# A change to a kernel

A Trainium2 kernel in Tile. Each change is traced through the code before it is run; then its result is given, and at the end why.

## The inputs

From the reference program:

~~~python
D_MODEL = 1024
BATCH = 1
SEQ = 256
DEPTH = 2
HEAD_DIM = 64
A_HEADS = D_MODEL // HEAD_DIM
A_CONFIGS = ((128, 1), (512, 4), (2048, 16))
N_A_GROUPS = len(A_CONFIGS)
B_Q_HEADS = D_MODEL // HEAD_DIM
B_KV_HEADS = 2
B_GROUP = B_Q_HEADS // B_KV_HEADS
B_WINDOW = 128
BLOCK = 128
D_FF = 2816
N_EXPERTS = 8
TOP_K = 2
D_EXPERT = 3584
PLE_DIM = 256
ROPE_THETA = 10000.0
EPS = 1e-6
NEG_INF = -1e30
N_A_LAYERS = (DEPTH + 1) // 2
N_B_LAYERS = DEPTH // 2
N_DENSE = (DEPTH + 1) // 2
N_MOE = DEPTH // 2
kernel_name = "yoco_dilated_swa_sink_moe_ple"
_drawn_inputs = setup_inputs
def setup_inputs(seed: int = 0) -> dict:
    key = jax.random.key(seed)
    ks = iter(jax.random.split(key, 32))
    f32 = jnp.float32
    def w(shape, fan_in):
        return jax.random.normal(next(ks), shape, f32) * (fan_in ** -0.5)
    def gain(shape):
        return 1.0 + 0.05 * jax.random.normal(next(ks), shape, f32)
    qkv_cols = N_A_GROUPS * 3 * A_HEADS * HEAD_DIM
    return {
        "x": jax.random.normal(next(ks), (BATCH, SEQ, D_MODEL), f32),
        "p": jax.random.normal(next(ks), (DEPTH, BATCH, SEQ, PLE_DIM), f32),
        "attn_norm": gain((DEPTH, D_MODEL)),
        "ffn_norm": gain((DEPTH, D_MODEL)),
        "a_w_qkv": w((N_A_LAYERS, D_MODEL, qkv_cols), D_MODEL),
        "a_w_o": w((N_A_LAYERS, A_HEADS * HEAD_DIM, D_MODEL), A_HEADS * HEAD_DIM),
        "kv_norm": gain((D_MODEL,)),
        "kv_w": w((D_MODEL, 2 * B_KV_HEADS * HEAD_DIM), D_MODEL),
        "b_w_q": w((N_B_LAYERS, D_MODEL, B_Q_HEADS * HEAD_DIM), D_MODEL),
        "b_sinks": jax.random.normal(next(ks), (N_B_LAYERS, B_Q_HEADS), f32),
        "b_w_o": w((N_B_LAYERS, B_Q_HEADS * HEAD_DIM, D_MODEL), B_Q_HEADS * HEAD_DIM),
        "dense_w1": w((N_DENSE, D_MODEL, D_FF), D_MODEL),
        "dense_w3": w((N_DENSE, D_MODEL, D_FF), D_MODEL),
        "dense_w2": w((N_DENSE, D_FF, D_MODEL), D_FF),
        "moe_router": w((N_MOE, D_MODEL, N_EXPERTS), D_MODEL),
        "moe_w1": w((N_MOE, N_EXPERTS, D_MODEL, D_EXPERT), D_MODEL),
        "moe_w3": w((N_MOE, N_EXPERTS, D_MODEL, D_EXPERT), D_MODEL),
        "moe_w2": w((N_MOE, N_EXPERTS, D_EXPERT, D_MODEL), D_EXPERT),
        "ple_norm": gain((DEPTH, D_MODEL)),
        "ple_w_gate": w((DEPTH, D_MODEL, D_MODEL), D_MODEL),
        "ple_w_proj": w((DEPTH, PLE_DIM, D_MODEL), PLE_DIM),
        "final_norm": gain((D_MODEL,)),
    }
def setup_inputs(seed=0):
    import zlib
    import numpy as np
    out = dict(_drawn_inputs(seed))
    spreads = {}
    factors = {'kv_norm': 2.892, 'b_sinks': 2.8, 'ple_norm': 2.959}
    for name, (base, spread) in spreads.items():
        noise = np.random.default_rng([zlib.crc32(name.encode()), seed]).standard_normal(out[name].shape)
        drawn = base * np.exp(spread * noise) if base else spread * noise
        out[name] = __import__('jax').numpy.asarray(drawn.astype(out[name].dtype))
    for name, factor in factors.items():
        out[name] = (out[name] * factor).astype(out[name].dtype)
    return out
~~~

## The kernel

This version passes the check below. Parts that the changes do not touch are left out, as marked.

~~~python
from contextlib import ExitStack
from heapq import heappop, heappush
import numpy as np
import concourse.bass as bass
import concourse.tile as tile
from concourse import mybir
from concourse._compat import with_exitstack
F32 = mybir.dt.float32
F32R = mybir.dt.float32r
BF16 = mybir.dt.bfloat16
I32 = mybir.dt.int32
AF = mybir.ActivationFunctionType
OP = mybir.AluOpType
AX = mybir.AxisListType
PSUM = bass.MemoryType.PSUM
D = 1024
S = 256
NB = 2
DC = 8
HD = 64
EPS = 1e-6
NEG = -1e30
# ... lines 23 to 36 stand in the diff
    def __init__(self):
        self.now = 0.0
        self.queue = {}
        self.ready = {}
        self.heap = []
        self.n = 0
    @staticmethod
    def span(ap):
        lo = ap.offset % ap.ap[0][0]
        return lo, lo + 1 + sum(step * (n - 1) for step, n in ap.ap[1:])
    def due(self, *aps):
        t = 0.0
        for ap in aps:
            a, b = self.span(ap)
            for (lo, hi), v in self.ready.get(ap.tensor.name, {}).items():
                if lo < b and a < hi:
                    t = max(t, v)
        return t
    def put(self, ap, t):
        a, b = self.span(ap)
        old = self.ready.get(ap.tensor.name, {})
        self.ready[ap.tensor.name] = {k: v for k, v in old.items() if k[0] < a or b < k[1]}
        self.ready[ap.tensor.name][a, b] = t
    def run(self, engine, ns, aps):
        t = max(self.now, self.queue.get(engine, 0.0), self.due(*aps)) + ns
        self.queue[engine] = t
        self.put(aps[0], t + 130.0)
        return t + 130.0
    def run_pe(self, ns, aps, due=None):
        self.now = max(self.now, self.due(*aps[1:]) if due is None else due) + ns
        self.put(aps[0], self.now + 190.0)
    def spawn(self, gen, t=0.0):
        self.n += 1
        heappush(self.heap, (max(self.now, t), self.n, gen))
    def start(self, gen):
        try:
            self.spawn(gen, next(gen))
        except StopIteration:
            pass
    def step(self):
        t, _, gen = heappop(self.heap)
        self.now = max(self.now, t)
        self.start(gen)
    def upto(self, t):
        while self.heap and self.heap[0][0] <= max(self.now, t):
            self.step()
    def until(self, cond):
        while not cond():
            self.step()
    def drain(self):
        while self.heap:
            self.step()
class Timed:
    def __init__(self, flow, name, engine, cost):
        self.flow = flow
        self.name = name
        self.engine = engine
        self.cost = cost
    def __getattr__(self, op):
        f = getattr(self.engine, op)
        def call(*a, **k):
            f(*a, **k)
            aps = [v for v in (*a, *k.values()) if isinstance(v, bass.AP)]
            n = max(v.free_size() for v in aps)
            self.flow.run(self.name, self.cost(op, n, aps, k), aps)
        return call
def vec_cost(op, n, aps, k):
    if op in ("tensor_scalar", "scalar_tensor_tensor"):
        return 130.0 + n / 0.96
    return 70.0 + n / 0.96
# ... lines 107 to 119 stand in the diff
        self.part = None
        self.specs = []
        self.loaded = 0
        self.conv = 0
        self.used = 0
        self.raw = {}
# ... lines 126 to 134 stand in the diff
        ts = self.times[lo.tensor.name]
        return ts[c * len(ts) // lo.shape[1]]
    def add(self, src, gain=None):
        self.specs.append((src, gain))
    def more(self, pool, n, tag, after, until=1 << 30):
        self.pools.append((pool, n, tag, until, [after] * n))
    def buffer(self, i):
        pool, n, tag, _, turns = min((p for p in self.pools if i < p[3]), key=lambda p: p[4][-p[1]])
        turns.append(i)
# ... lines 144 to 154 stand in the diff
        return turns[-n] < low
    def load(self, upto):
        dma = self.nc.sync.dma_start
        while self.loaded < min(upto, len(self.specs)):
            src, gain = self.specs[self.loaded]
            t, before = self.buffer(self.loaded)
            c, n = src.shape[1], int(np.prod(src.shape[2:]))
            if len(src.shape) == 3:
                dma(t[:, :c * n].rearrange("p (c n) -> p c n", c=c), src)
            else:
                v = t[:, :c * n].rearrange("p (c t n) -> p c t n", c=c, t=src.shape[2])
                for k in range(src.shape[2]):
# ... lines 167 to 181 stand in the diff
            self.part = [t, hi, lo, c, n, 0, self.pieces if gain is None else c, gain]
        t, hi, lo, c, n, j, k, gain = self.part
        m = c * n
        q = slice(m * j // k, m * (j + 1) // k)
        if gain is None:
            self.act.activation(hi[:, q], t[:, q], AF.Copy)
            self.vec.tensor_tensor(lo[:, q], t[:, q], hi[:, q].bitcast(F32), op=OP.subtract)
        else:
            g = gain[:, j:j + 1]
            self.act.activation(hi[:, q], t[:, q], AF.Copy, scale=g)
            self.vec.scalar_tensor_tensor(lo[:, q], t[:, q], g, hi[:, q].bitcast(F32), op0=OP.mult, op1=OP.subtract)
        self.times.setdefault(lo.tensor.name, []).append(self.flow.due(lo))
        self.part[5] += 1
        if j + 1 == k:
            self.ready[i] = (hi[:, :m].rearrange("p (c n) -> p c n", c=c),
# ... lines 197 to 203 stand in the diff
        while self.conv < upto and self.room(low):
            t = max(f.queue.get("act", 0.0), f.queue.get("vec", 0.0))
            if t > f.now + self.slack:
                yield t - self.slack + 1.0
            else:
                self.piece()
                yield f.now + 1.0
    def fill(self, n):
        for _ in range(n):
            if self.room(self.used):
                self.piece()
    def next(self, held=0):
# ... lines 216 to 222 left out
class Parts:
    def __init__(self, tiles, need=None):
        self.h, self.l = tiles
        self.need = need or (lambda c: None)
@with_exitstack
def trunk(ctx, tc, x, p, attn_norm, ffn_norm, a_w_qkv, a_w_o, kv_norm, kv_w, b_w_q, b_sinks,
# ... lines 229 to 232 left out
    flow = Flow()
    scal = Timed(flow, "act", nc.scalar, act_cost)
    act = scal.activation
    vec = Timed(flow, "vec", nc.vector, vec_cost)
    def mm(dst, lhsT, rhs, due=None, **kw):
        nc.tensor.matmul(dst, lhsT, rhs, **kw)
        n = rhs.free_size()
        flow.run_pe(max(107.0, n / 2.37) if rhs.dtype == F32R else max(215.0, n / 0.6), [dst, lhsT, rhs], due)
    def tr(dst, src):
        nc.tensor.transpose(dst, src, ident)
        flow.run_pe(109.0, [dst, src])
    def pool(name, bufs, stack=ctx, **kw):
        return stack.enter_context(tc.tile_pool(name=name, bufs=bufs, reuse_waits="tile", **kw))
    consts = pool("consts", 1)
    small = pool("small", 4)
# ... lines 248 to 257 stand in the diff
    def add_square(s, w, gain=None):
# ... lines 259 to 267 stand in the diff
                for w in (w1, w3):
                    for r in range(0, D, nr):
                        s.add(rows(w, r, nr, f0, fn))
            if prev is not None:
                pw, p0, pn = prev
# ... lines 273 to 288 stand in the diff
            for h in range(2):
                st.add(wq[:, 4 * h:4 * h + 4, g, :, hp, :])
    add_square(st, a_w_o[0])
    add_ffn(st, dense_seq())
    st.add(rows(ple_w_proj[0], 0, 256, 0, D))
    add_square(st, ple_w_gate[0], gcol[:, 2, :])
    st.add(rows(kv_w, 0, 1024, 0, 256), gcol[:, 3, :])
    for j in range(4):
# ... lines 297 to 307 stand in the diff
    for tb in range(NB):
        nc.sync.dma_start(xt[tb], x[0, 128 * tb:128 * (tb + 1), :])
        flow.put(xt[tb], (4100.0, 7300.0)[tb])
        if tb == 0:
            nc.scalar.dma_start(ident, mats[0])
            st.load(1)
# ... lines 314 to 318 left out
    def acc():
        return psA.tile([128, 512], F32, name="acc", tag="acc")
    def scr():
        return psB.tile([128, 512], F32, name="scr", tag="scr")
# ... lines 323 to 329 left out
    def half(n):
        return slice(512 * n, 512 * (n + 1))
    def flat(t):
        return t.rearrange("p c s -> p (c s)")
    def split(*parts):
        for hi, lo, src in parts:
            act(hi, src, AF.Copy)
        for hi, lo, src in parts:
            vec.tensor_tensor(lo, src, hi.bitcast(F32), op=OP.subtract)
    def hl_tiles(pl, shape, name, **kw):
        return tuple(pl.tile(shape, F32R, name=name + s, tag=name + s, **kw) for s in "hl")
    def transposes(h, k):
        t = scr()
        for c in range(k):
            tr(t[:, 128 * c:128 * (c + 1)], h[:, 128 * c:128 * (c + 1)])
        return t
    def turn(h, dst, c0, k):
        t = transposes(h, k)
        split((dst[0][:, c0:c0 + k, :], dst[1][:, c0:c0 + k, :],
               t[:, :128 * k].rearrange("p (c n) -> p c n", c=k)))
    def prod(dst, xs, c0, w, n0, n, start, stop, a=0, b=None):
# ... lines 351 to 359 left out
    class Norm:
        def __init__(self, gain=None, div=1, after=None):
            self.gain = gain
            self.div = div
            self.after = after
            self.ready = set()
            self.dst = {}
            self.ss = {}
            self.r = {}
        def half(self, tb, n):
            if n == 0:
                self.ss[tb] = small.tile([128, 8], F32, name="ss", tag="ss")
                self.r[tb] = self.ss[tb][:, 3:4]
                self.dst[tb] = hl_tiles(xtpool, [128, DC, 128], f"xT{tb}")
            flow.start(self.run(tb, n))
# ... lines 375 to 401 left out
        def get(self, tb):
            def need(c):
                flow.until(lambda: (tb, c // 4) in self.ready)
            need(0)
            return Parts(self.dst[tb], need)
    def square(get, done, late=False, fine=False):
# ... lines 408 to 410 left out
        accs = [[scr() if tb == 1 and (late and c0 or c0 > 512) else acc() for c0, _ in cuts[tb]] for tb in range(NB)]
        for k in range(2):
            w = []
            for tb in range(NB):
                for a, b in [(0, 3), (3, 4)] if late and (k, tb) == (1, 0) else [(0, 4)]:
                    for (c0, cn), ps in zip(cuts[tb], accs[tb]):
# ... lines 417 to 420 left out
                        if k == 1 and b == 4:
                            done(tb, slice(c0, c0 + cn), ps[:, :cn])
    def adder(nxt):
        def done(tb, cols, ps):
            v = xt[tb][:, cols]
            vec.tensor_tensor(v, v, ps, op=OP.add)
            nxt.half(tb, cols.start // 512)
        return done
# ... lines 429 to 437 stand in the diff
    rtab = [consts.tile([128, 2, HD], F32, name=f"rtab{tb}") for tb in range(NB)]
    def rope_tables(tb, r):
        vec.tensor_scalar(rtab[tb], ropet[:, tb], r, None, op0=OP.mult)
    def do_rope(dst, src, tb, nh, tmp):
        s4 = src.rearrange("p (h t d) -> p h t d", h=nh, t=2)
# ... lines 443 to 450 left out
        vec.tensor_tensor(dst, dst, tmp, op=OP.add)
# ... lines 452 to 457 left out
        for tb, (a, b) in enumerate(((0, 128), (128, 384))):
# ... lines 459 to 463 left out
        s = aw.tile([128, 384], F32, name="PT", tag="PT", bufs=4)
        act(s, t[:, :384], AF.Copy)
        return s
    def pv(o_ps, pts, V, first, last):
        for i in range(2):
            mm(o_ps[64 * i:64 * (i + 1), 0:256], V(i, 0), pts[i][:, 0:256], start=first, stop=False,
               skip_group_check=True)
        for i in range(2):
            mm(o_ps[64 * i:64 * (i + 1), 128:256], V(i, 1), pts[i][:, 256:384], start=False, stop=last,
               skip_group_check=True)
# ... lines 474 to 476 left out
    for tb in range(NB):
# ... lines 478 to 519 left out
        for tb in range(NB):
# ... lines 521 to 529 left out
        for tb in range(NB):
# ... lines 531 to 544 left out
        P = Pair()
        P.V = []
        P.Sm = [(aw.tile([128, 3, 128], F32, name="SmA", tag=f"SmA{i}"),
                 aw.tile([128, 3, 256], F32, name="SmB", tag=f"SmB{i}")) for i in range(2)]
        P.stat = small.tile([128, 32], F32, name="stat", tag="stat")
        P.mx = P.stat[:, 0:12].rearrange("p (i t g) -> p i t g", i=2, t=2)
# ... lines 551 to 569 left out
        ss = []
        for tb, (h1, h3) in enumerate(ps):
            s = pl.tile([128, 512], F32, name="sil", tag=f"sil{tb}")
# ... lines 573 to 579 left out
        for tb, s in enumerate(ss):
# ... lines 581 to 585 left out
        h1 = [scr() for _ in range(nt)]
# ... lines 587 to 605 left out
    def ffn_y(accs, hT, fn, start, stop, done=None):
        flow.until(lambda: len(hT) == len(accs))
        nk = fn * D // (128 * st.width)
        kc = fn // 128 // nk
        ws = [None] * nk
        for tb in range(len(hT)):
            for k in range(nk):
                if tb == 0:
                    ws[k] = st.next(k)
                for n in range(2):
                    last = k == nk - 1
# ... lines 617 to 621 left out
        for tb in range(NB):
# ... lines 623 to 628 left out
        for tb in range(NB):
# ... lines 630 to 633 left out
    def ple_proj(ppp, pTs):
        pps = []
        w = st.next()
        for tb in range(NB):
            pp = ppp.tile([128, D], F32, name="pp", tag=f"pp{tb}", bufs=1)
            for n in range(2):
                t = scr()
                prod(t, pTs[tb], 0, w, 512 * n, 512, True, True)
                act(pp[:, half(n)], t, AF.Copy, scale=0.5)
            pps.append(pp)
        return pps
    def gated(pl, pps, nrm, nxt):
        def done(tb, cols, ps):
            g = pl.tile([128, 512], F32, name="gate", tag="gate", bufs=2)[:, :cols.stop - cols.start]
            act(g, ps, AF.Tanh, scale=nrm.r[tb])
            vec.scalar_tensor_tensor(g, g, 1.0, pps[tb][:, cols], op0=OP.add, op1=OP.mult)
# ... lines 650 to 655 stand in the diff
    tri = rt.tile([128, 128], F32, name="tri")
    ones = rt.tile([128, 128], F32, name="ones")
    iota = rt.tile([128, 128], F32, name="iota")
    less = rt.tile([128, 64], F32, name="less")
    rw = rt.tile([128, DC, NE], F32, name="rw")
    for i, v in ((2, ple_norm[0]), (3, kv_norm), (4, attn_norm[1])):
        gain(i, v)
    l1s = ExitStack()
# ... lines 664 to 674 left out
    with ExitStack() as es:
        fw = pool("fw", 2, es)
        yacc = [[acc() for n in range(2)] for tb in range(NB)]
        prev = None
        for i, (_, fn) in enumerate(dense_chunks):
            res = []
# ... lines 681 to 683 left out
            prev = (res, fn)
# ... lines 685 to 691 left out
    if True:
# ... lines 693 to 784 left out
        for j in range(4):
            pq = [acc() for tb in range(NB)]
            u = quad(j, pq)
            for tb in range(NB):
                if j == 0:
                    xs = n_l1.get(tb)
# ... lines 791 to 795 left out
                xs = n_l1.get(tb)
# ... lines 797 to 803 left out
        a4 = rt.tile([128, NB, NE, NE], F32, name="a4")
        rank = rt.tile([128, NB, NE], F32, name="rank")
        sel = rt.tile([128, NB, NE], F32, name="sel")
        posm = rt.tile([128, NB, NE], F32, name="posm")
        gates = rt.tile([128, NB, NE], F32, name="gates")
        rstat = rt.tile([128, 8], F32, name="rstat")
        cnt = rt.tile([128, 8], I32, name="cnt")
        g16 = "p t e -> p (t e)"
# ... lines 812 to 825 stand in the diff
                yield flow.due(h)
                if self.logits is None:
                    self.logits = acc()
# ... lines 829 to 840 stand in the diff
                       start=n == 0 and c == 0, stop=n == 1 and c == 3, skip_group_check=True)
# ... lines 842 to 848 stand in the diff
                    vec.tensor_copy(lg[:, tb], self.logits[:, NE * tb:NE * (tb + 1)])
                    vec.tensor_tensor(d4[:, tb], lg[:, tb, None, :].to_broadcast([128, NE, NE]),
                                      lg[:, tb, :, None].to_broadcast([128, NE, NE]), op=OP.subtract)
                    a = a4[:, tb].rearrange(f64)
                    d = d4[:, tb].rearrange(f64)
                    vec.scalar_tensor_tensor(a, d, 0.0, less, op0=OP.is_equal, op1=OP.mult)
# ... lines 855 to 873 stand in the diff
        add1 = adder(n_f1)
        htok = None
        def last(tb, cols, ps):
            nonlocal htok
            if htok is None:
                l1s.close()
                htok = pool("htok", 4, gst, side="right")
            if (tb, cols.start) == (1, 512):
# ... lines 882 to 971 stand in the diff
        while 0 not in n_f1.chosen:
            yield flow.now + 100.0
        yield flow.due(sel)
        ps = acc()
        mm(ps[:, 0:8], tri, sel[:, 0], start=True, stop=False, skip_group_check=True)
        mm(ps[:, 8:16], ones, sel[:, 0], start=False, stop=False, skip_group_check=True)
        mm(ps[:, 16:24], ones, sel[:, 0], start=False, stop=False, skip_group_check=True)
        while 1 not in n_f1.chosen:
# ... lines 980 to 998 stand in the diff
        yield flow.due(gates)
        vec.tensor_tensor(gates, gates, sel, op=OP.mult)
# ... lines 1001 to 1065 stand in the diff
        if cols.start == 0:
            fin.append((small.tile([128, 8], F32, name="ss", tag="ss"), plw.tile([128, D], F32, name="h", tag=f"h{tb}")))
        flow.start(finish_run(tb, cols, *fin[tb]))
    def finish_run(tb, cols, ss, h):
        v = xt[tb][:, cols]
        yield flow.due(v)
        k = cols.start // 256
        act(junk[:, :cols.stop - cols.start], v, AF.Square, scale=1 / 32.0, accum_out=ss[:, k:k + 1])
# ... lines 1074 to 1080 left out
        if cols.stop % 512 == 0:
            vec.tensor_tensor(h[:, half(n)], xt[tb][:, half(n)], g_out[:, half(n)], op=OP.mult)
        if cols.stop < D:
            return
        yield flow.due(ms) + 700.0
        act(h[:, half(0)], h[:, half(0)], AF.Copy, scale=r)
        vec.tensor_scalar(h[:, half(1)], h[:, half(1)], r, None, op0=OP.mult)
        for n in range(2):
            nc.sync.dma_start(out[0, 128 * tb:128 * (tb + 1), half(n)], h[:, half(n)])
# ... lines 1090 to 1096 stand in the diff
    inv = (1.0 / (10000.0 ** (np.arange(HD // 2, dtype=np.float32) / (HD // 2)))).astype(np.float32)
    ang = pos[:, None] * inv[None, :]
    c, s = np.cos(ang), np.sin(ang)
    rope = np.stack([np.concatenate([c, c], 1), np.concatenate([-s, s], 1)], 1).astype(np.float32)
    rope = np.ascontiguousarray(rope.reshape(NB, 128, 2, HD).transpose(1, 0, 2, 3))
# ... lines 1102 to 1116 left out
    return dict(masks=masks, rope=rope, mats=mats, lessm=lessm)
# ... lines 1118 to 1135 left out
~~~

## The check

Each version is built for the chip and then run in the instruction-level simulator with its race detector on. The run must end, and the outputs must be finite and agree with the reference within bounds. A version can fail by a data race, a semaphore race, a deadlock, NaN or inf, wrong values, a read of memory that it has not written, or a refusal by the build. The simulator fills memory that was never written with NaN and refuses most reads of bytes that still belong to an earlier tile. Tile gives a tile its slot at its first write; tiles of one tag take their slots in the order in which the code first writes them, while other ready work may be reordered; a deadlock over slots is found when the kernel is built.

## Change 1, to the kernel above

~~~diff
--- before.py
+++ after.py
@@ -23,14 +23,16 @@
 FD = 2816
 FE = 3584
 NE = 8
-CAP = 128
+CAP = 96
+NG = CAP // 32
 BIG = 512.0
 NRAW = 5
-NRAWX = 5
-PLE_AT = 4
+NMA = 2
+NMB = 10
+PLE_AT = 2
 GY = 300.0
-WARM = {(1, 1): 12}
-WARM2 = 4
+WARM = {(1, 1): 3}
+WARM2 = 1
 NHL = 3
 AHEAD = ((1500, 2), (4000, 2), (4000, 2), (3000, 2), (2500, 2), (0, 4), (2500, 2), (3000, 4))
 class Flow:
@@ -107,13 +109,12 @@
 def act_cost(op, n, aps, k):
     return 95.0 + n / 1.2 + (95.0 if "accum_out" in k else 0.0)
 class Stream:
-    def __init__(self, nc, act, vec, flow, rawp, hlp, look, width):
+    def __init__(self, nc, act, vec, flow, rawp, look, width, nraw=NRAW):
         self.nc = nc
         self.act = act
         self.vec = vec
         self.flow = flow
         self.hls = []
-        self.more_split(hlp, NHL)
         self.look = look
         self.width = width
         self.phase(0)
@@ -126,9 +127,9 @@
         self.ready = {}
         self.times = {}
         self.dma = 3000.0
-        self.done = []
+        self.done = {}
         self.pools = []
-        self.more(rawp, NRAW, "raw", -1)
+        self.more(rawp, nraw, "raw", -1)
     def phase(self, i):
         self.slack, self.pieces = AHEAD[i]
     def due(self, lo, c):
@@ -144,11 +145,15 @@
         return pool.tile([128, self.width], F32, name=tag, tag=tag), turns[-1 - n]
     def more_split(self, pool, n, until=1 << 30):
         self.hls.append((pool, n, until, [-1] * n))
+    def skip_raw(self):
+        while self.conv < len(self.specs) and isinstance(self.specs[self.conv][1], str):
+            self.conv += 1
     def split_buffer(self, i):
         return min((p for p in self.hls if i < p[2]), key=lambda p: p[3][-p[1]])
     def room(self, low):
         if self.part is not None:
             return True
+        self.skip_raw()
         if self.conv == len(self.specs):
             return False
         _, n, _, turns = self.split_buffer(self.conv)
@@ -167,15 +172,35 @@
                     dma(v[:, :, k, :], src[:, :, k, :])
             self.raw[self.loaded] = (t, c, n, before, gain)
             self.loaded += 1
+    def landed(self, t, n, before):
+        self.dma = max(self.dma, self.done.get(before, 0.0)) + n * 1.32
+        self.flow.put(t, self.dma + 950.0)
+    def ahead_raw(self, low):
+        for i in range(low):
+            self.done.setdefault(i, self.flow.now)
+        while self.loaded < len(self.specs):
+            _, n, _, _, turns = min((p for p in self.pools if self.loaded < p[3]), key=lambda p: p[4][-p[1]])
+            if turns[-n] >= low:
+                break
+            self.load(self.loaded + 1)
+    def next_raw(self, held=0):
+        i = self.used
+        self.ahead_raw(i - held)
+        self.load(i + 1)
+        t, c, n, before, _ = self.raw.pop(i)
+        self.landed(t, c * n, before)
+        self.used += 1
+        self.skip_raw()
+        if self.conv < self.loaded:
+            self.flow.start(self.ahead(self.loaded, i - held))
+        return t[:, :c * n].rearrange("p (c n) -> p c n", c=c)
     def piece(self):
+        self.skip_raw()
         i = self.conv
         if self.part is None:
             self.load(i + 1)
             t, c, n, before, gain = self.raw.pop(i)
-            if 0 <= before < len(self.done):
-                self.dma = max(self.dma, self.done[before])
-            self.dma += c * n * 1.4225
-            self.flow.put(t, self.dma + 950.0)
+            self.landed(t, c * n, before)
             pool, _, _, turns = self.split_buffer(i)
             turns.append(i)
             hi, lo = (pool.tile([128, self.width], F32R, name=k, tag=k) for k in ("whi", "wlo"))
@@ -197,7 +222,8 @@
                              lo[:, :m].rearrange("p (c n) -> p c n", c=c))
             self.part = None
             self.conv += 1
-            self.done.append(self.flow.due(lo))
+            self.skip_raw()
+            self.done[i] = self.flow.due(lo)
     def ahead(self, upto, low):
         f = self.flow
         yield f.now + 1.0
@@ -248,10 +274,12 @@
     banks = ExitStack()
     psA = pool("psA", 4, banks, space=PSUM)
     psB = pool("psB", 4, banks, space=PSUM)
+    rt = pool("rt", 1)
     rawp = pool("rawp", NRAW)
-    hlp = pool("hlp", NHL)
-    xtpool = pool("xT", 2)
-    st = Stream(nc, scal, vec, flow, rawp, hlp, 3, 2048)
+    early = ExitStack()
+    hlp = pool("hlp", NHL, early)
+    xtpool = pool("xT", 2, early)
+    st = Stream(nc, scal, vec, flow, rawp, 3, 2048)
     gcol = consts.tile([128, 6, DC], F32, name="gcol")
     def rows(w, r0, nr, c0, ncol):
         return w[r0:r0 + nr, c0:c0 + ncol].rearrange("(c p) n -> p c n", p=128)
@@ -259,9 +287,9 @@
         for k in range(2):
             for n in range(2):
                 s.add(rows(w, 512 * k, 512, 512 * n, 512), None if gain is None else gain[:, 4 * k:4 * k + 4])
-    def add_ffn(s, seq, at=None, extra=None):
+    def add_ffn(s, seq):
         prev = None
-        for j, item in enumerate(list(seq) + [None]):
+        for item in list(seq) + [None]:
             if item is not None:
                 w1, w3, w2, f0, fn = item
                 nr = s.width * 128 // fn
@@ -273,16 +301,33 @@
                 nr = s.width * 128 // D
                 for r in range(0, pn, nr):
                     s.add(rows(pw, p0 + r, nr, 0, D))
-            if j == at:
-                s.add(extra)
             if item is not None:
                 prev = (w2, f0, fn)
+    def add_moe(s, seq, at=None, extra=None):
+        prev = None
+        where = 0
+        for j, item in enumerate(list(seq) + [None]):
+            if item is not None:
+                e, f0, fn = item
+                nr = s.width * 128 // fn
+                for r in range(0, D, nr):
+                    for w in (moe_w1, moe_w3):
+                        s.add(rows(w[0, e], r, nr, f0, fn), "raw")
+            if j == at:
+                s.add(extra, "raw")
+                where = len(s.specs)
+            if prev is not None:
+                e, f0, fn = prev
+                for r in range(0, fn, s.width * 128 // D):
+                    s.add(rows(moe_w2[0, e], f0 + r, s.width * 128 // D, 0, D), "raw")
+            prev = item
+        return where
     dense_chunks = [(0, 256)] + [(256 + 512 * i, 512) for i in range(5)]
-    moe_chunks = [(512 * i, 512) for i in range(7)]
+    moe_chunks = [(0, 1024), (1024, 1024), (2048, 1024), (3072, 512)]
+    def moe_seq(es):
+        return [(e, f0, fn) for e in es for f0, fn in moe_chunks]
     def dense_seq():
         return [(dense_w1[0], dense_w3[0], dense_w2[0], f0, fn) for f0, fn in dense_chunks]
-    def moe_seq(e):
-        return [(moe_w1[0, e], moe_w3[0, e], moe_w2[0, e], f0, fn) for f0, fn in moe_chunks]
     wq = a_w_qkv[0].rearrange("(c p) (g t h n) -> p c g t h n", p=128, g=3, t=3, h=8)
     for hp in range(8):
         for g in range(3):
@@ -297,11 +342,8 @@
         st.add(rows(b_w_q[0], 0, 1024, 256 * j, 256), gcol[:, 4, :])
     add_square(st, b_w_o[0])
     moe0 = len(st.specs)
-    add_ffn(st, [c for e in range(0, 4) for c in moe_seq(e)])
-    half_tiles = len(st.specs)
-    add_ffn(st, [c for e in range(4, NE) for c in moe_seq(e)],
-            3 * len(moe_chunks) + PLE_AT, rows(ple_w_proj[1], 0, 256, 0, D))
-    moe_tiles = len(st.specs)
+    add_moe(st, moe_seq(range(0, 4)))
+    moe_cut = add_moe(st, moe_seq(range(4, NE)), (NE - 5) * len(moe_chunks) + PLE_AT, rows(ple_w_proj[1], 0, 256, 0, D))
     add_square(st, ple_w_gate[1], gcol[:, 5, :])
     xt = [consts.tile([128, D], F32, name=f"x{tb}") for tb in range(NB)]
     ident = consts.tile([128, 128], F32, name="ident")
@@ -429,9 +471,8 @@
     gst = ExitStack()
     g_a0 = gain(0, attn_norm[0])
     nc.gpsimd.dma_start(ropet, rope)
-    rt = pool("rt", 1)
-    hls = ExitStack()
-    st.more_split(pool("hlx", 1, hls), 1, moe0)
+    st.more_split(hlp, NHL, moe0)
+    st.more_split(pool("hlx", 1, early), 1, moe0)
     at0 = ExitStack()
     aw = pool("aw", 2, at0)
     mk = pool("mk", 1, at0)
@@ -650,6 +691,7 @@
             vec.tensor_tensor(xt[tb][:, cols], xt[tb][:, cols], g, op=OP.add)
             nxt(tb, cols)
         return done
+    xnp = pool("xn", 1, side="right")
     htpool = pool("hT", 1, gst, side="right")
     g_f1 = bcast(ffn_norm[1], D, htpool, "gain")
     gain(5, ple_norm[1])
@@ -812,14 +854,21 @@
         f64 = "p e j -> p (e j)"
         def warm(n):
             t = scr()
-            v = flat(n_f1.dst[0][0])
+            v = n_f1.h0[0]
             for _ in range(n):
-                mm(t, v[:, :128], v[:, :512], start=True, stop=True)
+                mm(t, v[:, :128], v, start=True, stop=True)
         class TokenNorm(Norm):
             def __init__(self, g):
                 super().__init__(g)
                 self.chosen = set()
                 self.logits = None
+                self.h0 = {}
+                self.xn = [xnp.tile([128, D], F32, name=f"xn{tb}") for tb in range(NB)]
+            def half(self, tb, n):
+                if n == 0:
+                    self.ss[tb] = small.tile([128, 8], F32, name="ss", tag="ss")
+                    self.r[tb] = self.ss[tb][:, 3:4]
+                flow.start(self.run(tb, n))
             def run(self, tb, n):
                 h = htok.tile([128, 512], F32, name="h", tag="h")
                 vec.tensor_tensor(h, xt[tb][:, half(n)], self.gain[:, half(n)], op=OP.mult)
@@ -829,12 +878,9 @@
                 t = transposes(h, 4)
                 hT = htpool.tile([128, 512], F32, name="hT", tag="hT")
                 act(hT, t, AF.Copy)
-                hi = flat(self.dst[tb][0])
                 self.square(tb, n)
                 if n == 1:
                     self.factor(tb)
-                if (tb, n) == (1, 1):
-                    st.fill(1)
                 yield flow.due(hT)
                 for c in range(4):
                     mm(self.logits[:, NE * tb:NE * (tb + 1)], hT[:, 128 * c:128 * (c + 1)], rw[:, 4 * n + c, :],
@@ -842,7 +888,6 @@
                 if (tb, n) in WARM:
                     warm(WARM[tb, n])
                 if n == 0:
-                    self.h0 = getattr(self, "h0", {})
                     self.h0[tb] = h
                 else:
                     r = self.r[tb]
@@ -855,19 +900,9 @@
                     vec.scalar_tensor_tensor(a, d, 0.0, a, op0=OP.is_gt, op1=OP.add)
                     vec.tensor_reduce(rank[:, tb], a4[:, tb], axis=AX.X, op=OP.add)
                     vec.tensor_scalar(sel[:, tb], rank[:, tb], 1.5, None, op0=OP.is_lt)
-                    if tb == 1:
-                        st.fill(3)
                     for k, hk in ((0, self.h0[tb]), (1, h)):
-                        act(hi[:, half(k)], hk, AF.Copy, scale=r)
+                        act(self.xn[tb][:, half(k)], hk, AF.Copy, scale=r)
                     self.chosen.add(tb)
-                    self.h1 = getattr(self, "h1", {})
-                    self.h1[tb] = h
-            def low(self, k):
-                for tb in range(NB):
-                    hi, lo = flat(self.dst[tb][0]), flat(self.dst[tb][1])
-                    hk = (self.h0, self.h1)[k][tb]
-                    vec.scalar_tensor_tensor(lo[:, half(k)], hk, self.r[tb], hi[:, half(k)].bitcast(F32),
-                                             op0=OP.mult, op1=OP.subtract)
         n_f1 = TokenNorm(g_f1)
         flow.until(lambda: oT)
         st.phase(4)
@@ -882,90 +917,160 @@
                 st.phase(5)
             add1(tb, cols, ps)
         square(lambda tb: oT[tb], last, True)
-    hls.close()
-    st.more(pool("rawx", NRAWX), NRAWX, "rawx", moe0 - 2)
-    ybuf = [flat(t) for t in hl_tiles(xtpool, [128, DC, 128], "xT0")]
-    xbuf = hl_tiles(xtpool, [128, DC, CAP], "xT1")
+    early.close()
     selp = pool("sel", 2)
-    raws = ExitStack()
-    def more_raw(after, until):
-        st.more(pool("rawy", 1, raws), 1, "rawy", after, until)
-    more_raw(moe0 - 2, half_tiles)
+    st.more(pool("mwa", NMA), NMA, "mwa", moe0 - 2)
+    mws = ExitStack()
+    st.more(pool("mwb", NMB, mws), NMB, "mwb", moe0 - 2, moe_cut)
+    psH = psY = moep = None
+    def mm32(bank, j, xs, w, start, stop):
+        dst = bank[32 * j:32 * (j + 1), :w.free_size()]
+        nc.tensor.matmul(dst, xs, w, start=start, stop=stop)
+        flow.run_pe(w.free_size() / 2.4, [dst, xs, w])
     class Expert:
-        def __init__(self, e, fixed=None):
+        def __init__(self, e):
             self.e = e
-            self.P, self.PT = fixed or [selp.tile([128, NB, CAP], F32R, name=k, tag=k) for k in ("P", "PT")]
+            self.P = selp.tile([128, NB, CAP], F32, name="P", tag="P")
+            self.PT = selp.tile([128, NB, 128], F32R, name="PT", tag="PT")
+            self.x = selp.tile([128, DC, CAP], F32, name="xb", tag="xb")
+            self.ready = set()
             for tb in range(NB):
-                vec.tensor_scalar(self.P[:, tb, :], iota, posm[:, tb, e:e + 1], None, op0=OP.is_equal)
-            self.ready = set()
-            self.x = Parts(xbuf, lambda c: flow.until(lambda: c // 4 in self.ready))
+                vec.tensor_scalar(self.P[:, tb, :], iota[:, :CAP], posm[:, tb, e:e + 1], None, op0=OP.is_equal)
         def gather(self):
-            for part, q in ((0, 0), (0, 1), (1, 0), (1, 1)) if self.e == 0 else ((0, 0), (1, 0), (0, 1), (1, 1)):
+            for q in range(2):
                 t = scr()
                 for c in range(4):
                     for tb in range(NB):
-                        mm(t[:, 128 * c:128 * (c + 1)], n_f1.dst[tb][part][:, 4 * q + c, :], self.P[:, tb, :],
-                           start=tb == 0, stop=tb == 1)
-                act(flat(xbuf[part][:, 4 * q:4 * q + 4, :]), t, AF.Copy)
-                if part == 1:
-                    self.ready.add(q)
+                        mm(t[:, CAP * c:CAP * (c + 1)], n_f1.xn[tb][:, 128 * (4 * q + c):128 * (4 * q + c + 1)],
+                           self.P[:, tb, :], start=tb == 0, stop=tb == 1)
+                act(flat(self.x[:, 4 * q:4 * q + 4, :]), t[:, :4 * CAP], AF.Copy)
+                self.ready.add(q)
                 yield flow.now + GY
             t = scr()
             for tb in range(NB):
-                tr(t[:, 128 * tb:128 * (tb + 1)], self.P[:, tb, :].bitcast(F32))
-            vec.tensor_copy(flat(self.PT), t[:, :256])
-        def combine(self, nxt):
+                tr(t[:CAP, 128 * tb:128 * (tb + 1)], self.P[:, tb, :])
+            vec.tensor_copy(flat(self.PT[:CAP]), t[:CAP, :256])
+        def need(self, c):
+            flow.until(lambda: c // 4 in self.ready)
+        def combine(self, Y, nxt):
+            y = [moep.tile([128, 512], F32, name="ysum", tag=f"y{n}", bufs=1) for n in range(2)]
+            hi, lo = (moep.tile([128, D], F32R, name=k, tag=k, bufs=1) for k in ("yh", "yl"))
+            for n in range(2):
+                act(y[n][:CAP], Y[n][:CAP], AF.Copy)
+            for n in range(2):
+                for g, (bank, j) in enumerate((((1, 3), (2, 2), (2, 3)), ((0, 3), (2, 0), (2, 1)))[n]):
+                    v = y[n][32 * g:32 * (g + 1)]
+                    vec.tensor_tensor(v, v, Y[bank][32 * j:32 * (j + 1)], op=OP.add)
+                act(hi[:CAP, half(n)], y[n][:CAP], AF.Copy)
+                vec.tensor_tensor(lo[:CAP, half(n)], y[n][:CAP], hi[:CAP, half(n)].bitcast(F32), op=OP.subtract)
+            yield flow.due(lo)
             for tb in range(NB):
                 for n in range(2):
                     t = scr()
-                    mm(t, self.PT[:, tb, :], ybuf[0][:, half(n)], start=True, stop=False)
-                    mm(t, self.PT[:, tb, :], ybuf[1][:, half(n)], start=False, stop=True)
+                    mm(t, self.PT[:CAP, tb, :], hi[:CAP, half(n)], start=True, stop=False)
+                    mm(t, self.PT[:CAP, tb, :], lo[:CAP, half(n)], start=False, stop=True)
                     v = xt[tb][:, half(n)]
                     vec.scalar_tensor_tensor(v, t, gates[:, tb, self.e:self.e + 1], v, op0=OP.mult, op1=OP.add)
                     if nxt is not None:
                         nxt(tb, n)
                     else:
                         yield flow.now + 900.0
-    def experts(which, first=None, fixed=None, nxt=None, then={}):
+    def hidden(E, fn, res):
+        H = [psH.tile([128, 512], F32, name=f"H{i}", tag=f"H{i}") for i in range(3)]
+        n = fn // 2
+        kc = st.width // fn
+        for k0 in range(0, DC, kc):
+            w = [st.next_raw(i) for i in range(2)]
+            for c in range(kc):
+                k = k0 + c
+                E.need(k)
+                x = [E.x[:, k, 32 * g:32 * (g + 1)] for g in range(NG)]
+                a, b = ([v[:, c, n * i:n * (i + 1)] for v in w] for i in range(2))
+                flow.upto(max(flow.due(x[0]), flow.due(a[0])))
+                go = dict(start=k == 0, stop=k == DC - 1)
+                for i in range(2):
+                    for g in range(NG):
+                        mm32(H[i], g, x[g], a[i], **go)
+                    mm32(H[i], 3, x[0], b[i], **go)
+                for i in range(2):
+                    for g in (1, 2):
+                        mm32(H[2], 2 * i + g - 1, x[g], b[i], **go)
+        flow.start(hidden_tail(H, n, res))
+    def hidden_tail(H, n, res):
+        sa = moep.tile([128, 512], F32, name="sa", tag="sa", bufs=1)
+        sb = moep.tile([128, 512], F32, name="sb", tag="sb", bufs=1)
+        act(sa[:, :n], H[0][:, :n], AF.Silu)
+        act(sb[:64, :n], H[2][:64, :n], AF.Silu)
+        vec.tensor_tensor(sa[:, :n], sa[:, :n], H[1][:, :n], op=OP.mult)
+        vec.tensor_tensor(sb[:64, :n], sb[:64, :n], H[2][64:128, :n], op=OP.mult)
+        out = []
+        for v, m in ((sa, 128), (sb, 64)):
+            yield flow.due(v)
+            t = scr()
+            for i in range(n // 128):
+                nc.tensor.transpose(t[:, m * i:m * (i + 1)], v[:m, 128 * i:128 * (i + 1)], ident[:m, :m])
+                flow.run_pe(109.0, [t, v])
+            hT = moep.tile([128, 512], F32, name="hT", tag=f"hT{m}")
+            (act if m == 128 else vec.tensor_copy)(*[hT[:, :m * n // 128], t[:, :m * n // 128]] + [AF.Copy] * (m == 128))
+            out.append(hT[:, :m * n // 128].rearrange("p (i m) -> p i m", m=m))
+        res.append(out)
+    def output(Y, res, fn, first, last):
+        flow.until(lambda: res)
+        ha, hb = res[0]
+        m = fn // 256
+        nb = st.width // D
+        for i in range(2 * m):
+            if i % nb == 0:
+                w = st.next_raw()
+            x = [ha[:, i, 32 * g:32 * (g + 1)] for g in range(NG)] if i < m else \
+                [ha[:, i - m, 96:128]] + [hb[:, i - m, 32 * g:32 * (g + 1)] for g in range(2)]
+            a, b = (w[:, i % nb, half(n)] for n in range(2))
+            flow.upto(max(flow.due(x[0]), flow.due(x[2]), flow.due(a)))
+            go = dict(start=first and i < 2, stop=last and i >= 2 * m - 2)
+            if i % 2 == 0:
+                for g in range(NG):
+                    mm32(Y[0], g, x[g], a, **go)
+                mm32(Y[0], 3, x[0], b, **go)
+                for g in (1, 2):
+                    mm32(Y[2], g - 1, x[g], b, **go)
+            else:
+                for g in (1, 2):
+                    mm32(Y[2], g + 1, x[g], a, **go)
+                for g in range(NG):
+                    mm32(Y[1], g, x[g], b, **go)
+                mm32(Y[1], 3, x[0], a, **go)
+    def experts(which, first=None, nxt=None, then={}, ahead=True):
         E = {} if first is None else {first.e: first}
         nf = len(moe_chunks)
-        ahead = fixed is None
         def begin(e):
             if e not in E:
-                E[e] = Expert(e, fixed)
+                E[e] = Expert(e)
             flow.spawn(E[e].gather())
-        def products(e, res, f, accs):
-            def done(tb, cols, ps):
-                split((ybuf[0][:, cols], ybuf[1][:, cols], ps))
-            ffn_y([accs], res, 512, f == 0, f == nf - 1, done)
+        def products(e, res, f, Y):
+            output(Y, res, moe_chunks[f][1], f == 0, f == nf - 1)
             if f == nf - 1:
-                last = e == which[-1]
-                if last and nxt is not None:
-                    st.phase(7)
-                flow.spawn(E[e].combine(nxt if last else None), flow.due(*ybuf))
+                flow.start(E[e].combine(Y, nxt if e == which[-1] else None))
         prev = None
         for e in which:
             if e == which[0] and first is None or not ahead:
                 begin(e)
-            accs = [acc(), acc()]
+            Y = [psY.tile([128, 512], F32, name=f"Y{i}", tag=f"Y{i}") for i in range(3)]
             for f, (f0, fn) in enumerate(moe_chunks):
                 res = []
-                ffn_h(lambda tb: E[e].x, 1, fn, moep, None, res)
-                if ahead and f == nf - 1 and e != which[-1]:
+                hidden(E[e], fn, res)
+                if (e, f) in then:
+                    then[e, f]()
+                if not ahead:
+                    products(e, res, f, Y)
+                    continue
+                if f == nf - 2 and e != which[-1]:
                     begin(e + 1)
                 if prev is not None:
                     products(*prev)
-                prev = (e, res, f, accs)
-                if not ahead:
-                    products(*prev)
-                    prev = None
-                if (e, f) in then:
-                    then[e, f]()
-                if ahead and f == 2 and e != which[-1]:
-                    E[e + 1] = Expert(e + 1)
+                prev = (e, res, f, Y)
             if not ahead:
                 flow.drain()
-        if prev is not None:
+        if ahead:
             products(*prev)
         flow.drain()
     def route():
@@ -980,19 +1085,16 @@
             yield flow.now + 100.0
         yield flow.due(sel)
         mm(ps[:, 8:16], tri, sel[:, 1], start=False, stop=False, skip_group_check=True)
+        mm(ps[:, 16:24], ones, sel[:, 1], start=False, stop=True, skip_group_check=True)
         vec.scalar_tensor_tensor(posm.rearrange(g16), sel.rearrange(g16), -BIG, ps[:, 0:16], op0=OP.mult, op1=OP.add)
         if WARM2:
             warm(WARM2)
         first.append(Expert(0))
-        for k in range(2):
-            n_f1.low(k)
-        st.fill(4)
+        vec.tensor_reduce(rstat[:, 0:1], ps[:, 16:24], axis=AX.X, op=OP.max)
         yield from first[0].gather()
-        mm(ps[:, 16:24], ones, sel[:, 1], start=False, stop=True, skip_group_check=True)
+        vec.tensor_copy(cnt[:, 0:1], rstat[:, 0:1])
         for tb in range(NB):
             vec.tensor_scalar(lg[:, tb], lg[:, tb], n_f1.r[tb], None, op0=OP.mult)
-        vec.tensor_reduce(rstat[:, 0:1], ps[:, 16:24], axis=AX.X, op=OP.max)
-        vec.tensor_copy(cnt[:, 0:1], rstat[:, 0:1])
         vec.tensor_reduce(rstat[:, 1:3], lg, axis=AX.X, op=OP.max)
         vec.tensor_tensor(gates, lg, rstat[:, 1:3][:, :, None].to_broadcast([128, NB, NE]), op=OP.subtract)
         act(gates, gates, AF.Exp)
@@ -1001,65 +1103,87 @@
         vec.tensor_reduce(rstat[:, 3:5], gates, axis=AX.X, op=OP.add)
         vec.reciprocal(rstat[:, 5:7], rstat[:, 3:5])
         vec.tensor_tensor(gates, gates, rstat[:, 5:7][:, :, None].to_broadcast([128, NB, NE]), op=OP.mult)
+    def expert_pools(sb, ps, k):
+        nonlocal moep, psH, psY, psB
+        moep = pool(f"moe{k}", 2, sb, side="right")
+        psH = pool(f"psH{k}", 1, ps, space=PSUM)
+        psY = pool(f"psY{k}", 1, ps, space=PSUM)
+        psB = pool(f"psS{k}", 2, ps, space=PSUM)
     first = []
+    st.ahead_raw(st.used)
+    moes = ExitStack()
     flow.start(route())
     flow.until(lambda: first and len(first[0].ready) == 2)
-    st.phase(6)
     gst.close()
-    moes = ExitStack()
-    xes = ExitStack()
-    moep = pool("moe", 2, moes)
-    st.more(pool("rawz", 1, xes, side="right"), 1, "rawz", st.conv - 1, half_tiles)
+    banks.close()
+    expert_pools(moes, banks, 1)
     experts(range(0, 4), first=first[0])
     most = nc.values_load(cnt[0:1, 0:1], min_val=0, max_val=S,
                           skip_runtime_bounds_check_because="a count of at most 256 tokens")
+    st.ahead_raw(st.used)
     main = st
-    fixed = [selp.tile([128, NB, CAP], F32R, name=k, tag=k) for k in ("P", "PT")]
-    st.load(st.conv + NRAW + NRAWX)
     moes.close()
-    raws.close()
-    xes.close()
     banks.close()
-    with tc.If(most > CAP), ExitStack() as es:
-        psA = pool("psA2", 4, es, space=PSUM)
-        psB = pool("psB2", 4, es, space=PSUM)
-        moep = pool("moe2", 1, es)
-        st = Stream(nc, scal, vec, flow, pool("raw2", 1, es), pool("hl2", 1, es), 0, 1024)
-        for e in range(NE):
-            for chunk in moe_seq(e):
-                add_ffn(st, [chunk])
-        vec.tensor_scalar(posm.rearrange(g16), posm.rearrange(g16), -float(CAP), None, op0=OP.add)
-        experts(range(NE), fixed=fixed)
-        vec.tensor_scalar(posm.rearrange(g16), posm.rearrange(g16), float(CAP), None, op0=OP.add)
-    st = main
-    psA = pool("psA3", 4, banks, space=PSUM)
-    psB = pool("psB3", 4, banks, space=PSUM)
-    ppp = pool("ppp", 1, raws)
-    moep = pool("moe3", 2, moes)
-    st.more(pool("rawz", 1, xes, side="right"), 1, "rawz", st.conv - 1, moe_tiles)
+    def beyond(i):
+        nonlocal st, selp
+        sel1 = selp
+        with ExitStack() as es:
+            selp = pool(f"sel_{i}", 1, es, side="right")
+            expert_pools(es, es, f"_{i}")
+            st = Stream(nc, scal, vec, flow, pool(f"raw_{i}", 2, es, side="right"), 0, 1024, 2)
+            for item in moe_seq(range(NE)):
+                add_moe(st, [item])
+            vec.tensor_scalar(posm.rearrange(g16), posm.rearrange(g16), -float(CAP * i), None, op0=OP.add)
+            experts(range(NE), ahead=False)
+            vec.tensor_scalar(posm.rearrange(g16), posm.rearrange(g16), float(CAP * i), None, op0=OP.add)
+        st = main
+        selp = sel1
+    with tc.If(most > CAP):
+        beyond(1)
+        with tc.If(most > 2 * CAP):
+            beyond(2)
+    ppp = pool("ppp", 1, side="right")
+    expert_pools(moes, banks, 3)
     n_p1 = Norm(div=2)
     pT1 = []
     pps1 = []
     def load_p1():
-        t = moep.tile([128, 512], F32, name="sil", tag="sil0")
+        t = ppp.tile([128, 512], F32, name="p1")
         for tb in range(NB):
             nc.gpsimd.dma_start(t[:, 256 * tb:256 * (tb + 1)], p[1, 0, 128 * tb:128 * (tb + 1), :])
         flow.put(t, flow.now + 4000.0)
         def run():
             yield flow.due(t)
-            dst = [v.rearrange("p (c n) -> p c n", n=128) for v in ybuf]
-            turn(t, dst, 0, 4)
-            pT1.extend(Parts([v[:, 2 * tb:2 * tb + 2, :] for v in dst]) for tb in range(NB))
+            ps = transposes(t, 4)
+            v = ppp.tile([128, 2 * NB, 128], F32, name="pT1")
+            act(flat(v), ps, AF.Copy)
+            pT1.append(v)
         flow.start(run())
     def proj_p1():
+        nonlocal xtpool
         flow.until(lambda: pT1)
-        pps1.extend(ple_proj(ppp, pT1))
+        w = st.next_raw()
+        for tb in range(NB):
+            pp = ppp.tile([128, D], F32, name="pp", tag=f"pp{tb}")
+            for n in range(2):
+                t = scr()
+                for c in range(2):
+                    mm(t, pT1[0][:, 2 * tb + c, :], w[:, c, half(n)], start=c == 0, stop=c == 1)
+                act(pp[:, half(n)], t, AF.Copy, scale=0.5)
+            pps1.append(pp)
+        st.ahead_raw(st.used)
+        mws.close()
+        st.more_split(pool("hl2", NHL), NHL)
+        xtpool = pool("xT2", 1)
+        st.phase(6)
     experts(range(4, NE), nxt=n_p1.half, then={(NE - 1, PLE_AT - 1): load_p1, (NE - 1, PLE_AT): proj_p1})
-    xes.close()
+    st.phase(7)
     moes.close()
+    banks.close()
+    psA = pool("psA3", 4, banks, space=PSUM)
+    psB = pool("psB3", 4, banks, space=PSUM)
     tl = ExitStack()
     plw = pool("plw2", 1, tl, side="right")
-    st.load(len(st.specs))
     g_out = bcast(final_norm, D, plw, "g_out")
     fin = []
     def finish(tb, cols):
@@ -1090,7 +1214,6 @@
     square(n_p1.get, gated(plw, pps1, n_p1, finish), fine=True)
     flow.drain()
     tl.close()
-    raws.close()
     banks.close()
 def _constants():
     pos = np.arange(S, dtype=np.float32)
~~~

### Trace

1. Hunks in order.
- Constants: CAP 128→96, NG=3, NMA=2, NMB=10, PLE_AT=2, WARM counts.
- Stream: `nraw`; `done` becomes a dict; `skip_raw`, `landed`, `ahead_raw`, `next_raw` hand out unsplit F32 weight tiles.
- Pools: `rt` moves up; `hlp`, `xT`, `hlx` go into `early`; new right-side `xn`.
- `add_moe`, `moe_chunks` (1024, 1024, 1024, 512), `moe_cut`.
- `warm` reads `h0[0]`; TokenNorm writes `xn[tb]`; `low` removed.
- Pools `mwa` (2), `mwb` (10); `mm32`; Expert with F32 `P`, `x`; `combine` sums quadrants of Y0..Y2; `hidden`, `hidden_tail`, `output` on PSUM tags H0..H2, Y0..Y2.
- `route`: count matmul moved earlier; `expert_pools`; nested If; `load_p1`, `proj_p1`; psA3/psB3 later.

2. PSUM banks. `expert_pools`: psH 3 tags, psY 3 tags, psS 2 slots, 3+3+2 = 8 banks. `banks.close()` precedes each call. `route` leaves the rest of `gather` pending, and its later `scr()` takes the rebound `psB`; the reduce on `ps[:, 16:24]` is traced before `gather` begins. Eight banks fit exactly.

3. SBUF in the expert phase, per partition. Raw tiles are 2048×4 = 8 KiB: rawp 5, mwa 2, mwb 10 = 136 KiB. `sel`: (768+1024+3072)×2 = 9.5 KiB. `xn` 8 KiB. moe: y0, y1 4, yh/yl 8, sa/sb 4, hT128 and hT64 8 = 24 KiB. `ppp`: 2+2+8 = 12 KiB. `xt` 8 KiB. That is about 197.5 KiB before `rt` and the unseen consts, against about 208 usable. Inside the If: sel_i 4.75, moe 24, raw_i 8, nested twice 73.5 KiB?
 `beyond(1)` closes its ExitStack before the inner If opens, so only 36.75 KiB is live, in place of moe and ppp (36 KiB). The consts lines are left out, so the total cannot be formed; space stays an open risk.

4. Weight order. `add_moe` with width 2048, fn=1024: nr=256, four row groups, w1 then w3 each, c=2, n=1024. `hidden`: kc=2048//1024=2, four k0 trips, two `next_raw` each. For fn=512: nr=512, kc=4, two trips. w2: 256 rows per spec, `nb`=2; `output` with m=4 runs i=0..7 and takes four tiles, m=2 takes two. Specs per j: h(j), extra, w2(j−1); `experts` calls hidden, `then`, `products(*prev)`. `at`=(8−5)·4+2=14 is expert 7, chunk 2, equal to the key (7, 2). With width 1024 in `beyond`: kc=1, nb=1, two raw slots; `next_raw(1)` has low = i−1, so no tile in use is displaced. Producer and consumer agree.

5. `hidden` layout. `a` = first n columns of (w1, w3), `b` = second n. H0: a·w1 for groups 0–2, quadrant 3 = b·w1 group 0. H1 is the same for w3. H2: j = 2i+g−1 gives quadrants 0, 1 = b·w1 groups 1, 2 and quadrants 2, 3 = b·w3 groups 1, 2. Each quadrant holds one group with `start=k == 0`. The Trainium skill, PSUM — Partial Sum Buffer, states that groups in different quadrants of one bank are independent, and that column tiles may share a bank. All use K=128, one row tile.

6. `hidden_tail`. sa = silu(H0)·H1, all 128 partitions. `vec.tensor_tensor(sb[:64, :n], sb[:64, :n], H[2][64:128, :n])`: do inputs starting at partitions 0 and 64 get refused? The Trainium skill, VectorE: DVE Perf Modes, says the compiler compares the start partitions of the SBUF inputs, and the hang concerns two SBUF inputs in different quadrants. Here one input is SBUF and one PSUM, which also meets the limit of one PSUM input. The transposes fill m·n/128 columns of `t`: 512 and 256 for n=512, 256 and 128 for n=256, exactly the ranges copied. sb is read only on [:64].

7. `output`. Block i<m is `ha[:, i, group]`; i≥m takes `ha[..., 96:128]` for group 0 and `hb` for groups 1, 2, matching w2 rows f0+128i. Even i: Y0 q0–2 = half 0, Y0 q3 = half 1 group 0, Y2 q0, q1 = half 1 groups 1, 2. Odd i: Y2 q2, q3 = half 0 groups 1, 2, Y1 q0–2 = half 1, Y1 q3 = half 0 group 0. `start` holds at i=0 and i=1 of chunk 0, the first write of each set.
 `combine`: y0 = Y0[:96] + (Y1 q3, Y2 q2, Y2 q3); y1 = Y1[:96] + (Y0 q3, Y2 q0, Y2 q1). Both lists match. Each add has one SBUF input, 32 partitions, aligned starts.

8. Y slots, bufs=1. Next expert's Y tiles are created before `products(*prev)` finishes the old ones; a slot is given at first write. `flow.start(combine)` traces every read of Y before its first yield, and the new Y is first written one chunk later. H: `flow.start(hidden_tail)` traces the four H reads before yielding. No cycle forms there.

9. sa, sb, bufs=1; hT, bufs=2. The tail's transposes are traced after a yield. Could the next `act(sa…)` come first? `output` of chunk j runs `flow.until(lambda: res)` only after hidden(j+1) has started its tail. The tail is due a few µs after spawning, while `products(*prev)` and hidden(j+1) call `flow.upto` on every k (96+ matmuls of about 213 ns), so it is stepped first. hT(j+1) is written while hT(j) is read, hT(j+2) after output(j): two slots suffice.

10. Expert tiles, `sel` bufs=2. `begin(e+1)` at f=2 of expert e; combine(e−1) started at f=0 of e and its 900 ns yields end during f=1. PT(e+1) therefore follows the last read of PT(e−1). `PT[:CAP]`, `hi[:CAP]`, `lo[:CAP]` are written and read on 96 partitions only. Gather writes 384 columns of `t` and copies `t[:, :4*CAP]`. Its column groups run one after another, so a later start clears bits only of finished groups.

11. `xn` and `warm`. `xn[tb]` both halves are written before `chosen.add(tb)`, and `route` waits for both. `h0[0]` sits in `htok`, four slots for four tiles, read before `gst.close()`. The matmul is F32 by F32, 512 columns. `early.close()` follows `square`; TokenNorm no longer uses `xtpool`.

12. Route counts. The moved matmul adds `sel[:, 1]` to columns 16:24, bits set earlier. Mean load is 512/8 = 64 per expert; beyond 96, `beyond(1)` shifts `posm` by 96, and three passes cover 288 ≥ 256.

13. Tail. `mwb` has until=`moe_cut`, the index after the extra, so its last tile is consumed before `mws.close()`. `hls` between moe0 and `hl2` has no eligible pool: `ahead` starts only if `conv < loaded`, and after `skip_raw` conv is the ple_w_gate index. Before `proj_p1`, seven slots of lookahead against 4+4+2+2 = 12 remaining raw specs keep `loaded` below it. `xT2` exists before `n_p1.half`. The body of `next` is left out.

14. Weighing. No traced line gives a certain fault. The remaining risks are SBUF space (step 3) and trace order of the single-slot tiles (step 9). The riskiest new access is the product with `H[2][64:128, :n]`, closed by that operand lying in PSUM. The forecast is a pass, with a build refusal as the next most likely result.

Verdict before the run: it passes the check (chance of passing: 62 in 100).

### Result

The version passed the check. It also gave the right result on a Trainium2 chip.

## Why change 1 passed

A near version deadlocked:

~~~text
DeadlockException: Deadlock detected!
Tile xb_9916 (needed by I-9932, InstActivation from kernel.py::100) is waiting for a slot of tag 'xb' (without tag= or offset=, a tile's tag is its name) of pool 'sel_1' (bufs=1); all of that tag's slots are held by xb_9381.
Tile raw_9967 (needed by I-9968, InstDMACopy from kernel.py::168) is waiting for a slot of tag 'raw' (without tag= or offset=, a tile's tag is its name) of pool 'raw_1' (bufs=2); all of that tag's slots are held by raw_9919, raw_9921.
[cut]
~~~

From that version to this one (the hunks that bear on the fault; 3 others are left out):

~~~diff
--- before.py
+++ after.py
@@ -1037,5 +1040,5 @@
                     mm32(Y[1], g, x[g], b, **go)
                 mm32(Y[1], 3, x[0], a, **go)
-    def experts(which, first=None, nxt=None, then={}):
+    def experts(which, first=None, nxt=None, then={}, ahead=True):
         E = {} if first is None else {first.e: first}
         nf = len(moe_chunks)
@@ -1050,5 +1053,5 @@
         prev = None
         for e in which:
-            if e == which[0] and first is None:
+            if e == which[0] and first is None or not ahead:
                 begin(e)
             Y = [psY.tile([128, 512], F32, name=f"Y{i}", tag=f"Y{i}") for i in range(3)]
@@ -1058,4 +1061,7 @@
                 if (e, f) in then:
                     then[e, f]()
+                if not ahead:
+                    products(e, res, f, Y)
+                    continue
                 if f == nf - 2 and e != which[-1]:
                     begin(e + 1)
@@ -1063,5 +1069,8 @@
                     products(*prev)
                 prev = (e, res, f, Y)
-        products(*prev)
+            if not ahead:
+                flow.drain()
+        if ahead:
+            products(*prev)
         flow.drain()
     def route():
@@ -1123,7 +1132,8 @@
             expert_pools(es, es, f"_{i}")
             st = Stream(nc, scal, vec, flow, pool(f"raw_{i}", 2, es, side="right"), 0, 1024, 2)
-            add_moe(st, range(NE))
+            for item in moe_seq(range(NE)):
+                add_moe(st, [item])
             vec.tensor_scalar(posm.rearrange(g16), posm.rearrange(g16), -float(CAP * i), None, op0=OP.add)
-            experts(range(NE))
+            experts(range(NE), ahead=False)
             vec.tensor_scalar(posm.rearrange(g16), posm.rearrange(g16), float(CAP * i), None, op0=OP.add)
         st = main
~~~

The weak place is the overflow path `beyond`, whose pool `sel_{i}` has one slot per tag.

In the near version `beyond` called `experts(range(NE))` with lookahead. At `f == nf - 2`, `begin(e + 1)` created the next expert's `xb`, while the last `hidden` of expert e, traced later, still read the current one. The message shows this: the activation I-9932 writing `xb_9916` waits for the single slot of `sel_1`, held by `xb_9381`.

The message is cut, so the rest of the cycle is only likely. The stalled gather keeps its `scr` tiles in the two-slot pool and the matmuls behind it stop. `raw_9919` and `raw_9921` are then never freed, `raw_9967` waits, and the last readers of `xb_9381` get no weights.

The rule comes from the check and the message. A tile takes its slot at its first write, and the holder frees it only after all its readers. Tile finds such a cycle at build, so no program exists.

`experts(range(NE), ahead=False)` closes it. `products(e, res, f, Y)` and `continue` skip the early `begin`, and `flow.drain()` traces the whole `combine` before the next expert begins. `add_moe(st, [item])` gives the matching weight order. The main path keeps the lookahead lines, protected by `pool("sel", 2)`.

The trace in hindsight. No step examined the deciding place. Step 10 checked "`sel` bufs=2" and never the one-slot `sel_{i}`, which `ahead=False` protects. Steps 4, 5 and 7 carried the value argument.

Step 9, "only after hidden(j+1) has started its tail", is false in `beyond`: there `output` follows hidden(j) directly. It is also false for the closing `products(*prev)` after the loop on the main path, where no hidden(j+1) exists.

Step 4, "With width 1024 in `beyond`: kc=1", holds only for fn=1024. For the last chunk, fn=512, kc is 1024//512 = 2, and `add_moe` matches it with nr=256.

Step 13, "4+4+2+2 = 12", is false. After the extra come 4+4+4+2 = 14 raw specs, still more than seven slots.

Steps 3 and 13 rested on left-out lines, and steps 9 and 10 on timing guesses. The result settles SBUF space, slot order and the PSUM operand at partition 64. No run shown says whether `beyond` executed.

To carry over. When a software-pipelined loop is reused with a pool of fewer slots, check each tag separately. With one slot per tag, the next item's tile should not be first written before the last reader of the current tile is traced, and the order of loaded weights must follow the order of use.
